# A change to a kernel

A Trainium2 kernel in raw Bass. Each change is traced through the code before it is run; then its result is given, and at the end why.

## The inputs

From the reference program:

~~~python
D_MODEL = 1024
BATCH = 1
SEQ = 128
DEPTH = 2
DEC_BATCH = 1
DEC_SEQ = 128
PAST_LEN = 128
GRID_W = 64
HD = 64
A_HEADS = 8
A_KV_HEADS = 2
A_GROUP = A_HEADS // A_KV_HEADS
WINDOW = 128
BLK = 128
B_HEADS = 4
B_HD = 64
C_HEADS = 8
C_NOPE = 64
C_ROPE = 32
C_V = 64
Q_LORA = 256
KV_LORA = 128
BRANCH_A = A_HEADS * HD
BRANCH_B = B_HEADS * 2 * B_HD
BRANCH_C = C_HEADS * C_V
IN_SPLITS = (A_HEADS * HD, A_KV_HEADS * HD, A_KV_HEADS * HD,
             B_HEADS * 2 * B_HD, B_HEADS * 2 * B_HD, B_HEADS * 2 * B_HD,
             Q_LORA, KV_LORA, C_ROPE, 3 * D_MODEL)
IN_COLS = sum(IN_SPLITS)
N_EXPERTS = 64
TOP_K = 6
N_GROUPS = 8
TOPK_GROUPS = 4
F_EXPERT = 256
F_SHARED = 256
ROUTED_SCALE = 2.5
QBLK = 128
ROPE_BASE = 10000.0
EPS = 1e-6
NEG = -1e30
kernel_name = "hybrid_diffusion_prefix_trunk_step"
~~~

The reference program's inputs, by name, type and shape:

~~~text
x_prompt: float32 [1, 128, 1024]
x_sample: float32 [1, 128, 1024]
cache_swa_k: float32 [1, 2, 128, 2, 64]
cache_swa_v: float32 [1, 2, 128, 2, 64]
cache_dif_k: float32 [1, 2, 128, 4, 2, 64]
cache_dif_v: float32 [1, 2, 128, 4, 128]
cache_mla_ckv: float32 [1, 2, 128, 128]
cache_mla_kpe: float32 [1, 2, 128, 32]
c: float32 [1, 1024]
c_ctx: float32 [1024]
w_mod: float32 [2, 1024, 6144]
b_mod: float32 [2, 6144]
norm_attn_pre: float32 [2, 1024]
norm_attn_post: float32 [2, 1024]
norm_ffn_pre: float32 [2, 1024]
norm_ffn_post: float32 [2, 1024]
w_in: float32 [2, 1024, 5792]
swa_sink: float32 [2, 8]
dif_lq1: float32 [2, 64]
dif_lk1: float32 [2, 64]
dif_lq2: float32 [2, 64]
dif_lk2: float32 [2, 64]
dif_subln: float32 [2, 128]
mla_q_norm: float32 [2, 256]
mla_w_uq: float32 [2, 256, 768]
mla_kv_norm: float32 [2, 128]
mla_w_ukv: float32 [2, 128, 1024]
w_branch_a: float32 [2, 512, 1024]
w_branch_b: float32 [2, 512, 1024]
w_branch_c: float32 [2, 512, 1024]
w_out: float32 [2, 1024, 1024]
router_w: float32 [2, 1024, 64]
router_bias: float32 [2, 64]
moe_w_gate: float32 [2, 64, 1024, 256]
moe_w_up: float32 [2, 64, 1024, 256]
moe_w_down: float32 [2, 64, 256, 1024]
shared_w_gate: float32 [2, 1024, 256]
shared_w_up: float32 [2, 1024, 256]
shared_w_down: float32 [2, 256, 1024]
~~~

## The kernel

This version passes the check below. Parts that the changes do not touch are left out, as marked.

~~~python
import math
from contextlib import ExitStack
import numpy as np
import concourse.bass as bass
from concourse import mybir
from concourse.bass import ds
F32 = mybir.dt.float32
I32 = mybir.dt.int32
U32 = mybir.dt.uint32
ALU = mybir.AluOpType
ACT = mybir.ActivationFunctionType
X = mybir.AxisListType.X
P = 128
D = 1024
KC = D // P
# ... lines 16 to 20 left out
A_HEADS, A_KV, HD = 8, 2, 64
B_HEADS = 4
C_HEADS, C_NOPE, C_ROPE, C_V = 8, 64, 32, 64
C_QK = C_NOPE + C_ROPE
# ... lines 25 to 35 left out
QA, KA, VA = 0, 512, 640
# ... lines 37 to 46 left out
L_GL01, L_UQ, L_GL, L_BR, L_OUT, L_SH = 34, 36, 37, 47, 53, 57
# ... lines 48 to 51 left out
PREP_JOBS = 25
# ... lines 53 to 57 left out
ATT = [(br, t, g) for br in "ABC" for t, n in ((0, 2), (1, 4)) for g in range(n)]
# ... lines 59 to 61 left out
    half = dim // 4
# ... lines 63 to 77 left out
def constants():
    tables = [np.eye(P, dtype=np.float32), np.ones((P, P), np.float32)]
    tables += rope_tables(HD, P, 0)
    tables += rope_tables(C_ROPE, C_QK, C_NOPE)
# ... lines 82 to 84 left out
    tables.append(np.repeat(T - np.arange(T, dtype=np.float32).reshape(2, P).T, 2, axis=1))
    lam = [[0.8 - 0.6 * math.exp(-0.3 * l), 1.0 - (0.8 - 0.6 * math.exp(-0.3 * l))] for l in range(DEPTH)]
    return np.concatenate(tables, axis=1), np.array(lam, np.float32)
def hybrid_layers(nc, a, o):
    with ExitStack() as ctx:
# ... lines 90 to 93 left out
        PS = ctx.enter_context(nc.psum_tensor("PS", [P, 8, 512], F32))
# ... lines 95 to 97 left out
        cst = {n: const[:, i * P:(i + 1) * P] for i, n in enumerate(CONSTS)}
# ... lines 99 to 109 left out
        sink = sb("sink", [P, A_HEADS])
        nsink = sb("nsink", [P, A_HEADS])
# ... lines 112 to 118 left out
        sinke = sb("sinke", [P, 2, 4])
# ... lines 120 to 146 left out
        w_ukv = view(4192, C_HEADS, C_NOPE + C_V)
# ... lines 148 to 150 left out
        qA = view(8192, 4, T)
# ... lines 152 to 155 left out
        kC = view(14208, C_HEADS, 384)
        vA = view(17280, 3, P)
# ... lines 158 to 164 left out
        lam_in = view(21248, 4, HD)
        lam_t = view(21504, 2, HD)
        qcn = view(21760, 2, T)
        ckvT = view(22272, 384)
# ... lines 169 to 226 left out
        prep_done, prep_ev = sem("prep_done"), sem("prep_ev")
        sink_exp = sem("sink_exp")
        lam_dot, lam_exp = sem("lam_dot"), sem("lam_exp")
        scores_done, negm_ready, prob_exp, prob_ready, prob_tr, probT_ready, pv_done, o_ready = (
            sem("scores_done"), sem("negm_ready"), sem("prob_exp"), sem("prob_ready"), sem("prob_tr"),
# ... lines 232 to 268 left out
        def _(sp):
            passes = sp.alloc_register("sp_passes")
            sp.reg_mov(passes, 0)
            for l in range(DEPTH):
                rounds = sp.snap(l * ROUNDS + sp.snap(passes, min_val=0, max_val=8) * PASS_ROUNDS)
                def load(n, dst, src, base=rounds):
                    sp.wait_ge(ring_free, (base + n // RING_SLOTS) * RING_SLOTS + n % RING_SLOTS + 1)
                    sp.dma_start(dst, src).then_inc(ring_in[n % RING_SLOTS], 16)
# ... lines 277 to 300 left out
            for i, name in enumerate(("y_prompt", "y_prompt", "y_sample", "y_sample")):
# ... lines 302 to 306 left out
        def _(pool):
# ... lines 308 to 315 left out
            for l in range(DEPTH):
# ... lines 317 to 335 left out
                pool.dma_start(st_kpe[:, 0:C_NOPE], at_layer(a["cache_mla_ckv"][0], l)[:, :, 0:C_NOPE].rearrange("o s d -> s (o d)")).then_inc(caches_in, 16)
                pool.dma_start(st_kpe[:, C_NOPE:C_QK], at_layer(a["cache_mla_kpe"][0], l).rearrange("o s d -> s (o d)")).then_inc(caches_in, 16)
                pool.dma_start(vA[:, 2, :], at_layer(a["cache_swa_v"][0], l).rearrange("o s h d -> s (o h d)")).then_inc(caches_in, 16)
# ... lines 339 to 341 left out
                for i, name in enumerate(("dif_lq1", "dif_lq2", "dif_lk1", "dif_lk2")):
                    pool.dma_start(lam_in[:, i, :], at_layer(a[name], l).broadcast_to([P, HD])).then_inc(lam_loaded, 16)
                pool.dma_start(lamc[:], at_layer(a["lam_consts"], l).broadcast_to([P, 2])).then_inc(lam_loaded, 16)
                pool.dma_start(sink[:], at_layer(a["swa_sink"], l).broadcast_to([P, A_HEADS])).then_inc(lam_loaded, 16)
                pool.dma_start(rbias[:], at_layer(a["router_bias"], l).broadcast_to([P, N_EXPERTS])).then_inc(lam_loaded, 16)
                pool.dma_start(w_kvk.rearrange("p k n -> p (k n)"), at_layer(a["w_kvk"], l).rearrange("o p n -> p (o n)")).then_inc(weights_in, 16)
                pool.dma_start(w_ukv.rearrange("p h n -> p (h n)"), at_layer(a["mla_w_ukv"], l).rearrange("o p n -> p (o n)")).then_inc(weights_in, 16)
# ... lines 349 to 351 left out
                pool.dma_start(at_layer(o["swa_v"][0], l).rearrange("o s h d -> s (o h d)"), vA[:, 0, :]).then_inc(state_out, 16)
# ... lines 353 to 357 left out
                pool.wait_ge(prep_ev, l * PREP_JOBS + 14)
# ... lines 359 to 410 left out
        def _(pe):
# ... lines 412 to 421 left out
            for l in range(DEPTH):
# ... lines 423 to 429 left out
                def normalised(call, t, src, bank, frees=0):
                    pe.wait_ge(xn_ready, l * 4 + (2 * call + t + 1))
                    for c in range(KC):
                        last = transpose(PS[:, bank + c // 4, (c % 4) * P:(c % 4 + 1) * P], src[:, t, c * P:(c + 1) * P])
# ... lines 434 to 440 left out
                def mod_batch(batch, frees=0, steps=range(MOD_BATCH)):
                    group, half = divmod(batch, 2)
# ... lines 443 to 455 left out
                def mod_transposes(group, quarters, frees=0):
                    pe.wait_ge(mod_staged, l * 3 + group + 1)
                    for i, q_ in enumerate(quarters):
# ... lines 459 to 476 left out
                def cached_keys():
# ... lines 478 to 481 left out
                    last.then_inc(prep_done, 1)
                    transpose(PS[:, 3, 0:P], st_ka)
                    transpose(PS[:, 3, P:2 * P], st_ckv)
                    transpose(PS[0:C_QK, 3, 2 * P:3 * P], st_kpe).then_inc(prep_done, 1)
# ... lines 486 to 534 left out
                def swap_heads(i, src, job):
                    projected(job)
                    if i > 2:
                        pe.wait_ge(prep_ev, l * PREP_JOBS + i)
                    pe.matmul(PS[:, 7, :], cst["swap_ab"], src, start=True, stop=True).then_inc(prep_done, 1)
                project(4, L_QD[1])
                swap_heads(2, qA[:, :, P:T], 1)
# ... lines 542 to 566 left out
                for k in range(KC):
                    last = pe.matmul(PS[0:C_QK, 0, T:2 * T], w_kvk[:, k, C_NOPE:C_NOPE + C_QK], hT[:, k, :],
# ... lines 569 to 575 left out
                def prep_bank(i):
                    if i >= 5:
                        pe.wait_ge(prep_ev, l * PREP_JOBS + i - 4)
# ... lines 579 to 582 left out
                pe.matmul(PS[0:C_QK, b, P:T], cst["swap_c"][0:C_QK, 0:C_QK], kC[0:C_QK, 0, P:T], start=True, stop=True).then_inc(prep_done, 1)
# ... lines 584 to 586 left out
                last.then_inc(prep_done, 1)
                pe.wait_ge(prep_ev, l * PREP_JOBS + 5)
                pe.wait_ge(sq_ready, l * 2 + 1)
                for c in range(2):
                    last = pe.matmul(PS[:, 7, 0:T], ones, sq_lora[:, c, :], start=(c == 0), stop=(c == 1))
                last.then_inc(ssq_ready, 1)
                project_rows(Z_VD + 1, L_VD[1])
                gate_job(0)
                pe.wait_ge(ssq_read, l * NORMS + 1)
                pe.wait_ge(sq_ready, l * 2 + 2)
                pe.matmul(PS[:, 7, 0:T], ones, sq_lora[:, 2, :], start=True, stop=True).then_inc(ssq_ready, 1)
                gate_job(1)
                arrived(L_UQ)
                pe.wait_ge(mod_read, l * 3 + 3)
                pe.wait_ge(lora_ready, l * 2 + 1)
                w = ring[:, L_UQ % RING_SLOTS, 0:2 * C_HEADS * C_QK].rearrange("p (k n) -> p k n", k=2)
                for i in range(4):
                    b = prep_bank(7 + i)
                    for h in range(2):
                        for k in range(2):
                            last = pe.matmul(PS[0:C_QK, b, h * T:(h + 1) * T], w[:, k, (2 * i + h) * C_QK:(2 * i + h + 1) * C_QK],
                                             qcn[:, k, :], start=(k == 0), stop=(k == 1))
                            if i == 0 and h == 0 and k == 0:
                                release(last)
                    last.then_inc(prep_done, 1)
                project(Z_GL + 2, L_GL)
                for i in range(2):
                    b = prep_bank(11 + i)
                    pe.wait_ge(prep_ev, l * PREP_JOBS + 9 + 2 * i)
                    pe.matmul(PS[0:C_QK, b, :], cst["swap_c"][0:C_QK, 0:C_QK], qC[0:C_QK, 4 * i:4 * i + 4, P:T],
                              start=True, stop=True).then_inc(prep_done, 1)
                pe.wait_ge(lora_ready, l * 2 + 2)
                b = prep_bank(13)
                transpose(PS[:, b, 0:P], kA[:, 0:P])
                transpose(PS[:, b, P:2 * P], ckvT[:, 0:P])
                transpose(PS[:, b, 2 * P:2 * P + C_QK], kC[0:C_QK, 0, 0:P], C_QK).then_inc(prep_done, 1)
# ... lines 623 to 629 stand in the diff
                              start=True, stop=True).then_inc(prep_done, 1)
                def scores(u):
                    br, t, g = ATT[u]
# ... lines 633 to 647 stand in the diff
                            h = (n // 2) * g + j
                            last = pe.matmul(PS[:, b + m, j * kn:(j + 1) * kn], qB[HD * m:HD * (m + 1), h, q0:q0 + P],
                                             kB[HD * m:HD * (m + 1), h, k0:k0 + kn], start=True, stop=True)
                        else:
                            h = n * g + i
                            last = pe.matmul(PS[:, b, i * kn:(i + 1) * kn], qC[0:C_QK, h, q0:q0 + P],
                                             kC[0:C_QK, h, k0:k0 + kn], start=True, stop=True)
                    last.then_inc(scores_done, 1)
                def transposes(u):
                    br = ATT[u][0]
                    pe.wait_ge(prob_ready, l * UNITS + u + 1)
                    if u >= 1:
                        pe.wait_ge(probT_ready, l * UNITS + u)
                    for i in range(2 if br == "B" else 4):
                        last = transpose(PS[:, 6, i * P:(i + 1) * P], prob[:, u % 2, i * P:(i + 1) * P])
                    last.then_inc(prob_tr, 1)
                def weighted_values(u):
                    br, t, g = ATT[u]
                    pe.wait_ge(probT_ready, l * UNITS + u + 1)
                    if u >= 1:
                        pe.wait_ge(o_ready, l * UNITS + u)
                    heads = (2 if t == 0 else 1) if br == "B" else (4 if t == 0 else 2)
                    for kt in range(t + 1):
                        for i in range(heads):
# ... lines 672 to 678 stand in the diff
                                v = vC[:, tile, h * C_V:(h + 1) * C_V]
                            if br == "B":
# ... lines 681 to 687 stand in the diff
                            else:
                                last = pe.matmul(out, v, weights, start=(kt == 0), stop=(kt == t), skip_group_check=True)
                    last.then_inc(pv_done, 1)
                def branch_part(j, n):
                    half, jj = divmod(j, 4)
                    b = BRANCH_BANKS[j % 3]
                    src, br = ((qA, 0), (qC, 2), (qB, 1))[n]
                    if n == 0 and j >= 3:
                        pe.wait_ge(merged_ready, l * KC + j - 2)
                    if jj == 0:
                        arrived(L_BR + 3 * half + br)
                    w = wide(L_BR + 3 * half + br)
                    for k in range(4):
                        last = pe.matmul(PS[:, b + n // 2, (n % 2) * T:(n % 2 + 1) * T], w[:, k, jj * P:(jj + 1) * P], src[:, k, :],
                                         start=(k == 0), stop=(k == 3))
                        if n == 0 and k == 0 and jj == 0:
                            release(last, 1 if half == 0 else 3)
                    if n == 2:
                        last.then_inc(branch_done, 1)
                for s in range(UNITS + 2):
                    if s < UNITS:
                        scores(s)
                    if s // 2 + 4 < 12:
                        gate_job(s // 2 + 4, (s % 2,))
                    if s == UNITS - 1:
                        pe.wait_ge(z_ev, l * projections_out(Z_JOBS - 1) + projections_out(Z_GL + 11))
                        branch_part(0, 0)
                    if s == UNITS:
                        branch_part(1, 0)
                    if 1 <= s <= UNITS:
                        transposes(s - 1)
                    if s >= 2:
                        weighted_values(s - 2)
                pe.wait_ge(od_scaled, l + 1)
# ... lines 722 to 773 left out
                def shared_gate_up(t, steps=range(KC)):
                    for k in steps:
                        if t == 0 and k % 4 == 0:
                            arrived(L_SH + k // 4)
                        last = pe.matmul(PS[:, 2 + t, :], h2T[:, k, t * P:(t + 1) * P], wide(L_SH + k // 4)[:, k % 4, :],
                                         start=(k == 0), stop=(k == KC - 1))
                        if t == 1 and k == 4:
                            release(last)
                    if k == KC - 1:
                        last.then_inc(shared_gu, 1)
                def shared_transposes(t):
                    pe.wait_ge(shared_hid, l * 2 + t + 1)
                    for f in range(2):
                        last = transpose(PS[:, 2 + t, f * P:(f + 1) * P], sh_rows[:, t, f * P:(f + 1) * P])
                        if t == 0 and f == 0:
                            release(last)
                    last.then_inc(shid_tr, 1)
                def shared_down(t, parts=range(2)):
                    if t == 0:
                        arrived(L_SH + 2)
                    pe.wait_ge(shid_ready, l * 2 + t + 1)
                    pe.wait_ge(htok_ready, l * 4 + 2 * t + 2)
                    for half in parts:
                        for f in range(2):
                            last = pe.matmul(PS[:, 4 + 2 * t + half, :], shid[:, f, t * P:(t + 1) * P],
                                             down_slot(L_SH + 2)[:, f, half * HALF:(half + 1) * HALF],
                                             start=(f == 0), stop=(f == 1), skip_group_check=True)
                    return last
                pe.wait_ge(rw_in, (l + 1) * 16)
                router(0, frees=2)
                for half in range(2):
                    token_rows(0, half)
                shared_gate_up(0, range(6))
                normalised(1, 1, xn2, 6)
                shared_gate_up(0, range(6, 7))
                logits(0)
                router(1)
                shared_gate_up(0, range(7, KC))
# ... lines 812 to 818 stand in the diff
                r0 = N_EXPERTS
                pe.matmul(PS[:, 0, r0:r0 + 2], ahead, sel[:, 0, 0:2], start=True, stop=True, skip_group_check=True)
                pe.matmul(PS[:, 0, r0 + 2:r0 + 4], ahead, sel[:, 1, 0:2], start=True, stop=False, skip_group_check=True)
                pe.matmul(PS[:, 0, r0 + 2:r0 + 4], ones, sel[:, 0, 0:2], start=False, stop=True, skip_group_check=True).then_inc(ranks_done, 1)
# ... lines 823 to 829 stand in the diff
                    last.then_inc(first_done, 1)
                    for t in range(2):
                        last = pe.matmul(PS[:, 1, 2:4], first_hot[:, t, :], h2x[:, t, D:D + 2], start=(t == 0), stop=(t == 1), skip_group_check=True)
                    last.then_inc(first_done, 1)
                shared_transposes(0)
                pe.wait_ge(gw_ready, l + 1)
                pe.wait_ge(first_hot_ready, pe.snap(before_l + l) * 4 + 4)
                first_tokens()
                shared_down(0, range(1))
                shared_transposes(1)
                shared_down(0, range(1, 2))
                release(shared_down(1))
                pe.wait_ge(npass_ready, l + 1)
                apart(pe)
                npass = pe.value_load(npass_i[0:1, 0:1], min_val=1, max_val=4)
                with pe.Fori(0, npass) as p:
                    q = pe.snap(before_l + p)
                    base = pe.snap(q * PASS_ROUNDS)
                    done = pe.snap(q * N_EXPERTS)
                    pairs = pe.snap(q * PAIRS)
                    pe_gathers = [pe.snap(q * (16 * len(range(i, PAIRS, XG)))) for i in range(XG)]
                    def transpose_lists():
                        pe.wait_ge(list_ready, q + 1)
                        apart(pe)
                        for e in range(2):
                            last = pe.matmul(PS[e * CAP:(e + 1) * CAP, 2, 0:PAIRS], lists, ident[0:N_EXPERTS, e:N_EXPERTS:2],
                                             start=True, stop=True)
                        last.then_inc(list_tr, 1)
                    def gate_up(g):
                        if g:
                            pe.wait_ge(xe_ready, done + (2 * g + 2))
                        for k in range(KC):
                            if g == 0 and k % 4 == 0:
                                pe.wait_ge(xe_ready, done + (k // 4 + 1))
                            for e in range(2):
# ... lines 865 to 871 stand in the diff
                                                 start=(k == 0), stop=(k == KC - 1), skip_group_check=True)
                                if e == 0 and (k == 4 or (k == 0 and g >= 1)):
                                    release(last, 2)
                        last.then_inc(gu_done, 1)
                    def transpose_hidden(g):
                        pe.wait_ge(hid_ready, done + (2 * g + 2))
                        for f in range(2):
                            last = transpose(PS[:, 0, f * P:(f + 1) * P], hid_rows[:, f * P:(f + 1) * P])
                            if f == 0 and g == 0:
                                release(last, 2)
                        last.then_inc(hid_tr, 1)
                    def down(g):
                        arrived_pair(6 * g + 4, base)
                        pe.wait_ge(hidT_ready, pairs + (g + 1))
                        if g >= 1:
                            pe.wait_ge(og_ready, done + 2 * g)
                        for half in range(2):
                            if g == 0 and half:
                                pe.wait_ge(xe_ready, done + 4)
                            for f in range(2):
                                for e in range(2):
                                    w = down_slot(6 * g + 4 + e)
                                    last = pe.matmul(PS[e * CAP:(e + 1) * CAP, 2 + half, :], hid[:, f, e * CAP:(e + 1) * CAP],
                                                     w[:, f, half * HALF:(half + 1) * HALF], start=(f == 0), stop=(f == 1), skip_group_check=True)
                            last.then_inc(down_done, 1)
                    def transpose_inputs(g, half, frees=0):
                        bank = 3 if g <= 1 and half else 1
                        if half == 0:
                            pe.wait_ge(xg_in[g % XG], pe_gathers[g % XG] + 16 * (g // XG + 1))
                        if g >= 1 and not (g == 1 and half):
                            pe.wait_ge(xe_ready, done + (2 * g + half))
                        for c in range(4):
                            last = transpose(PS[:, bank, c * P:(c + 1) * P], xg[:, g % XG, (4 * half + c) * P:(4 * half + c + 1) * P])
                            if c == 0 and frees:
# ... lines 906 to 948 left out
        def _(act):
# ... lines 950 to 957 left out
            for l in range(DEPTH):
                before_l = act.snap(passes, min_val=0, max_val=8)
                def squares(dst, src):
                    act.activation(dst, src, ACT.Square).then_inc(sq_ready, 1)
                def sum_of_squares(i, src, junk):
                    act.activation(junk, src, ACT.Square, accum_out=sums[:, i:i + 1]).then_inc(sum_done, 1)
# ... lines 964 to 973 left out
                for t in range(2):
                    for half, cols in enumerate(HALVES):
# ... lines 976 to 987 left out
                for j in range(2):
                    act.activation(qA[:, 2 * j:2 * j + 2, :], halves(projected(j)), ACT.Copy).then_inc(z_ev, 1)
                b = projected(2)
                act.activation(kA[:, 0:T], b[:, 0:T], ACT.Copy).then_inc(z_ev, 1)
                act.activation(vA[:, 0:2, :], halves(b[:, T:2 * T]), ACT.Copy).then_inc(z_ev, 1)
                for j in (3, 4):
                    if j == 4:
                        stage_mod(1)
                    act.activation(qB[:, 2 * j - 6:2 * j - 4, :], halves(projected(j)), ACT.Copy).then_inc(z_ev, 1)
                for j in (5, 6):
                    act.activation(kB[:, 2 * j - 10:2 * j - 8, 0:T], halves(projected(j)), ACT.Copy).then_inc(z_ev, 1)
                act.wait_ge(lam_dot, l + 1)
                act.activation(lame[:, 0:2], lame[:, 2:4], ACT.Exp).then_inc(lam_exp, 1)
                act.activation(qcT, halves(projected(Z_QC)), ACT.Copy).then_inc(z_ev, 1)
                b = projected(Z_KVC)
                act.activation(kvcT, b[:, 0:T], ACT.Copy).then_inc(z_ev, 1)
                act.activation(kC[0:C_QK, 0, 0:T], b[0:C_QK, T:2 * T], ACT.Copy).then_inc(z_ev, 1)
                act.wait_ge(z_ev, l * projections_out(Z_JOBS - 1) + projections_out(Z_KVC))
                squares(sq_lora[:, 0:2, :], qcT)
                squares(sq_lora[:, 2, :], kvcT)
                stage_mod(2)
                for j in range(2):
                    act.activation(vB[:, 0:2, j * T:(j + 1) * T], halves(projected(Z_VD + j)), ACT.Copy).then_inc(z_ev, 1)
                def gate_tanh(g):
                    act.activation(gates[:, 2 * g:2 * g + 2, :], halves(projected(Z_GL + g)), ACT.Tanh, scale=0.5).then_inc(z_ev, 1)
                act.wait_ge(post_sums, l + 1)
                for g in range(4):
                    if g == 2:
                        act.wait_ge(rows_out, (l + 1) * MOD_BATCH * 16)
                    gate_tanh(g)
                def exponentiate(u):
                    br, t, g = ATT[u]
                    act.wait_ge(negm_ready, l * UNITS + u + 1)
                    b = 2 + 2 * (u % 2)
                    n, kn = (4, P) if t == 0 else (2, 2 * P)
                    if u >= 2:
                        act.wait_ge(prob_tr, l * UNITS + u - 1)
                    if br == "A":
# ... lines 1026 to 1032 stand in the diff
                def copy_probT(u):
                    n = 2 if ATT[u][0] == "B" else 4
                    act.wait_ge(prob_tr, l * UNITS + u + 1)
                    if u >= 2:
                        act.wait_ge(pv_done, l * UNITS + u - 1)
                    act.activation(probT[:, u % 2, 0:n * P], PS[:, 6, 0:n * P], ACT.Copy).then_inc(probT_ready, 1)
                def square_differences(u):
                    br, t, g = ATT[u]
                    act.wait_ge(o_ready, l * UNITS + u + 1)
                    for i in (2 * g, 2 * g + 1) if t == 0 else (B_HEADS + g,):
                        if i:
                            act.wait_ge(od_sum, l * 2 * B_HEADS + i)
                        act.activation(od_sq, od[:, i, :], ACT.Square, accum_out=od_ssq[:, i:i + 1]).then_inc(od_sum, 1)
                act.wait_ge(prep_ev, l * PREP_JOBS + PREP_JOBS)
                for s in range(UNITS + 1):
                    if s < UNITS:
                        exponentiate(s)
                    if s % 2 == 1 and s // 2 + 4 < 12:
                        gate_tanh(s // 2 + 4)
                    if s >= 1:
                        copy_probT(s - 1)
                    if 10 <= s <= 15:
                        square_differences(s - 4)
                for i in range(2):
                    act.wait_ge(od_tr, l * 2 + i + 1)
                    act.activation(qB[:, 2 * i:2 * i + 2, :], halves(bank(4 + i)), ACT.Copy, scale=subl[:, 0:1]).then_inc(od_ready, 1)
                act.wait_ge(state_out, (l + 1) * 6 * 16)
                def branch_sums(t, parts=(0, 1)):
                    for half in parts:
                        cols = HALVES[half]
                        act.wait_ge(wout_done, l * 4 + 2 * t + half + 1)
                        sum_of_squares(4 + 4 * t + half, bank(4 + 2 * t + half), xn2[:, t, cols])
                def residual_sums(t):
                    for half, cols in enumerate(HALVES):
                        act.wait_ge(x1_ready, l * 4 + 2 * t + half + 1)
# ... lines 1068 to 1133 left out
                for t in range(2):
                    for half, cols in enumerate(HALVES):
# ... lines 1136 to 1139 left out
        def _(dve):
# ... lines 1141 to 1162 left out
            for l in range(DEPTH):
# ... lines 1164 to 1167 left out
                def rstd(n, src, channels, scratch, eps=EPS):
                    var, y, t = scratch
                    dve.wait_ge(ssq_ready, l * NORMS + n + 1)
                    ve.tensor_scalar(var, src, 1.0 / channels, eps, ALU.mult, ALU.add).then_inc(ssq_read, 1)
# ... lines 1172 to 1208 left out
                def take_gains(i, t, rows, rows_in):
                    dve.wait_ge(postb_in, (l * 2 + rows_in) * 2 * 16)
                    for half, cols in enumerate(HALVES):
                        dve.wait_ge(sum_done, l * SUMS + 2 * i + half + 1)
                        step.add(ve.tensor_tensor(rows[:, t, cols], PS[:, 4 + 2 * t + half, :], postb[:, t, cols], ALU.mult))
                def add_rows(r, t, rows, done):
                    for half, cols in enumerate(HALVES):
# ... lines 1216 to 1232 left out
                def mod_add(group, halves):
                    dve.wait_ge(mod_tr, l * 3 + group + 1)
                    src = PS[:, (1, 5, 6)[group], :].rearrange("p (a b g r) -> p a g b r", a=2, b=2, g=4)
                    for a_ in halves:
# ... lines 1237 to 1239 left out
                        ins = ve.tensor_tensor(dst, src[:, a_, :, :, 0:2], bias, ALU.add)
# ... lines 1241 to 1253 left out
                def prep(i):
                    dve.wait_ge(prep_done, l * PREP_JOBS + i + 1)
                    return PS[:, 7 if 2 <= i <= 4 else 2 + i % 5, :]
                b = prep(0)
                ve.tensor_copy(kB[:, :, T:T + P], b.rearrange("p (h s) -> p h s", h=4)).then_inc(prep_ev, 1)
                b = prep(1)
                step(ve.tensor_copy(kA[:, T:T + P], b[:, 0:P]))
                step(ve.tensor_copy(ckvT[:, T:T + P], b[:, P:2 * P]))
                ve.tensor_copy(kC[C_NOPE:C_QK, :, T:T + P], per_column(b[C_NOPE:C_QK, 2 * P:3 * P], [C_ROPE, C_HEADS, P], 1)).then_inc(prep_ev, 1)
                dve.wait_ge(lam_loaded, (l + 1) * 7 * 16)
                step(ve.tensor_scalar(nsink[:], sink[:], -1.0, None, ALU.mult))
# ... lines 1265 to 1272 left out
                def rotate_heads(i, dst):
                    b = prep(i).rearrange("p (h s) -> p h s", h=4)
                    rotate(dst[:, :, P:T], b, per_column(cst["cos_ab"], [P, 4, P], 1), per_column(cst["sin_ab"], [P, 4, P], 1), rope4).then_inc(prep_ev, 1)
                    dve.wait_ge(prep_ev, l * PREP_JOBS + i + 1)
                rotate_heads(2, qA)
# ... lines 1278 to 1286 left out
                    ins = ve.scalar_tensor_tensor(out=post_sb[:, i, :], in0=post_sb[:, i, :], scalar=ROOT_SCALE, in1=post_pack[:, 2 * i + 1, :],
                                                  op0=ALU.mult, op1=ALU.mult)
                    if i == 0:
                        step(ins)
                    else:
                        ins.then_inc(post_sums, 1)
                dve.wait_ge(lam_exp, l + 1)
                step(ve.tensor_tensor(lame[:, 2:3], lame[:, 1:2], lame[:, 0:1], ALU.subtract))
                step(ve.tensor_tensor(lame[:, 3:4], lame[:, 2:3], lamc[:, 0:1], ALU.subtract))
                b = prep(5)
                step(rotate(kA[:, P:T], b[:, 0:P], cst["cos_ab"], cst["sin_ab"], rope_t[:, 0:P]))
                rk = slice(C_NOPE, C_QK)
                step(rotate(kC[rk, 0, P:T], b[rk, P:T], cst["cos_c"][rk, :], cst["sin_c"][rk, :], rope_t[rk, P:T]))
                ve.tensor_copy(kC[rk, 1:C_HEADS, 0:T], kC[rk, 0:1, 0:T].broadcast_to([C_ROPE, C_HEADS - 1, T])).then_inc(prep_ev, 1)
                b = prep(6)
                ve.tensor_copy(state[:, 0:512], b).then_inc(prep_ev, 1)
                r = rstd(0, PS[:, 7, 0:T], Q_LORA, norm_scratch(19968, T))
                step(ve.scalar_tensor_tensor(out=qcn[:, 0, :], in0=qcT[:, 0, :], scalar=parT[:, 64:65], in1=r, op0=ALU.mult, op1=ALU.mult))
                ve.scalar_tensor_tensor(out=qcn[:, 1, :], in0=qcT[:, 1, :], scalar=parT[:, 65:66], in1=r, op0=ALU.mult, op1=ALU.mult).then_inc(lora_ready, 1)
                dve.wait_ge(lora_ready, l * 2 + 1)
                r = rstd(1, PS[:, 7, 0:T], KV_LORA, norm_scratch(19968, T))
                ve.scalar_tensor_tensor(out=ckvT[:, 0:T], in0=kvcT, scalar=parT[:, 66:67], in1=r, op0=ALU.mult, op1=ALU.mult).then_inc(lora_ready, 1)
                dve.wait_ge(lora_ready, l * 2 + 2)
                for i in range(4):
                    b = prep(7 + i)
                    ve.tensor_copy(qC[0:C_QK, 2 * i:2 * i + 2, :], b[0:C_QK, :].rearrange("p (h t) -> p h t", h=2)).then_inc(prep_ev, 1)
                dve.wait_ge(prep_ev, l * PREP_JOBS + 11)
                qk = slice(0, C_QK)
                for i in range(2):
                    b = prep(11 + i)[qk].rearrange("p (h s) -> p h s", h=4)
                    rotate(qC[qk, 4 * i:4 * i + 4, P:T], b, per_column(cst["cos_c"][qk, :], [C_QK, 4, P], 1),
                           per_column(cst["sin_c"][qk, :], [C_QK, 4, P], 1), rope4[qk]).then_inc(prep_ev, 1)
                    dve.wait_ge(prep_ev, l * PREP_JOBS + 12 + i)
                b = prep(13)
                step(ve.tensor_copy(state[:, 512:768], b[:, 0:2 * P]))
# ... lines 1322 to 1328 stand in the diff
                def row_maxima(u):
                    br, t, g = ATT[u]
                    dve.wait_ge(scores_done, l * UNITS + u + 1)
                    b = 2 + 2 * (u % 2)
# ... lines 1333 to 1347 stand in the diff
                    br, t, g = ATT[u]
                    n, kn = (4, P) if t == 0 else (2, 2 * P)
                    dve.wait_ge(prob_exp, (l * UNITS + u + 1) * 4)
                    s, r = psums[:, u % 2, 0:n], prec[:, u % 2, 0:n]
                    if br == "A":
                        dve.wait_ge(sink_exp, l * 6 + u + 1)
                        step(ve.tensor_tensor(s, s, sinke[:, u % 2, 0:n], ALU.add))
                    step(ve.reciprocal(r, s))
                    if br == "B":
                        step(ve.tensor_scalar(r[:, n // 2:n], r[:, n // 2:n], lame[:, 3:4], None, ALU.mult))
                    pr = prob[:, u % 2, :].rearrange("p (i k) -> p i k", k=kn)
                    ins = ve.tensor_tensor(pr, pr, per_column(r, [P, n, kn], 2), ALU.mult)
                    if br == "B":
                        step(ins)
                        ins = ve.tensor_tensor(prob[:, u % 2, 0:T], prob[:, u % 2, 0:T], prob[:, u % 2, T:2 * T], ALU.add)
                    ins.then_inc(prob_ready, 1)
                def heads_out(u):
                    br, t, g = ATT[u]
                    dve.wait_ge(pv_done, l * UNITS + u + 1)
                    q_ = {"A": qA, "C": qC}.get(br)
                    if br == "B":
                        if t == 0 and g == 0:
                            dve.wait_ge(state_out, (l + 1) * 6 * 16)
                        i, n = t * B_HEADS + (2 - t) * g, 2 - t
                        ins = ve.tensor_copy(od[:, i:i + n, :], PS[:, 7, 0:n * P].rearrange("p (h d) -> p h d", h=n))
                    elif t == 0:
                        ins = ve.tensor_copy(q_[:, 2 * g:2 * g + 2, 0:P], PS[:, 7, 0:T].rearrange("p (h s) -> p h s", h=2))
                    else:
                        ins = ve.tensor_copy(q_[:, g, P:T], PS[:, 7, 0:P])
                    ins.then_inc(o_ready, 1)
                for s in range(UNITS + 3):
                    late = s >= UNITS - 2
                    if s < UNITS and not late:
                        row_maxima(s)
# ... lines 1382 to 1461 left out
                def first_tokens():
                    for j in range(4):
                        t, e = divmod(j, 2)
# ... lines 1465 to 1525 left out
                            pstep(ve.tensor_scalar(ranks[:], ranks[:], float(CAP), None, ALU.add))
                            first_tokens()
                    first_row(uses + 1)
                    assert pstep.n == PASS_STEPS, pstep.n
                dve.reg_add(passes, passes, npass)
                step = Chain(tail_step, l * TAIL_STEPS)
                for t in range(2):
                    take_gains(6 + t, t, moe_scaled, 2)
                r = both_roots(6)
                for t in range(2):
                    add_rows(r[:, t:t + 1], t, moe_scaled, x_ready)
                assert step.n == TAIL_STEPS, step.n
def rows_by_partition(w):
    rows, n = w.shape[-2:]
    lead = w.shape[:-2]
    v = w.reshape(*lead, rows // P, P, n)
    return np.ascontiguousarray(np.moveaxis(v, -3, -2)).reshape(*lead, P, rows // P * n)
def pack_blocks(w):
    out = np.zeros((DEPTH, LOADS, P, 2048), np.float32)
    for l in range(DEPTH):
        def put(n, matrix):
            packed = rows_by_partition(matrix)
            out[l, n, :, :packed.shape[-1]] = packed
        for batch in range(6):
            for b in range(MOD_BATCH):
                put(L_MOD[batch] + b, w["w_mod"][l][256 * b:256 * (b + 1), 1024 * batch:1024 * (batch + 1)])
        w_in = w["w_in"][l]
        for j in range(2):
            heads = [w_in[:, QA + 256 * (m % 2) + HD * (2 * j + m // 2):][:, :HD] for m in range(4)]
            put(L_QA[j], np.concatenate(heads, axis=1))
        for n, c0 in ((L_KVA, KA), (L_QD[0], QD), (L_QD[1], QD + 256), (L_KD[0], KD), (L_KD[1], KD + 256),
                      (L_VD[0], VD), (L_VD[1], VD + 256), (L_QC, QC)):
            put(n, w_in[:, c0:c0 + 256])
        for j in range(2):
            put(L_GL01 + j, w_in[:, GL + 256 * j:GL + 256 * (j + 1)])
# ... lines 1561 to 1569 stand in the diff
                put(L_OUT + 2 * half + rows, w["w_out"][l][512 * rows:512 * rows + 512, 512 * half:512 * half + 512])
            put(L_SH + rows, gate_up[512 * rows:512 * rows + 512])
        put(L_SH + 2, w["shared_w_down"][l])
    return out
def pack_post(w):
    out = np.zeros((DEPTH, MOD_BATCH, 32, 4, T), np.float32)
    rows = (w["b_mod"][:, 2 * D:3 * D], w["norm_attn_post"], w["b_mod"][:, 5 * D:6 * D], w["norm_ffn_post"])
    for i, row in enumerate(rows):
        out[:, :, 0:2, i, :] = row.reshape(DEPTH, MOD_BATCH, 1, T)
    return out.reshape(DEPTH, P, 4 * T)
def pack_experts(w):
    gate_up = np.concatenate([w["moe_w_gate"], w["moe_w_up"]], axis=3)
    gate_up = gate_up.reshape(DEPTH, N_EXPERTS, 2, 4, P, 2 * F_EXPERT).transpose(0, 1, 2, 4, 3, 5).reshape(DEPTH, N_EXPERTS, 2, P, 2048)
    down = rows_by_partition(w["moe_w_down"]).reshape(DEPTH, N_EXPERTS, 1, P, 2048)
    parts = np.concatenate([gate_up, down], axis=2).reshape(DEPTH, PAIRS, 2, 3, P, 2048)
    return np.ascontiguousarray(parts.transpose(0, 1, 3, 4, 2, 5)).reshape(DEPTH, PAIRS, 3, P, 4096)
_INS = ["x_prompt", "x_sample", "cache_swa_k", "cache_swa_v", "cache_dif_k", "cache_dif_v", "cache_mla_ckv",
        "cache_mla_kpe", "c", "c_ctx", "b_mod", "norm_attn_pre", "norm_ffn_pre",
        "swa_sink", "dif_lq1", "dif_lk1", "dif_lq2", "dif_lk2", "dif_subln", "mla_q_norm",
        "mla_kv_norm", "mla_w_ukv", "router_bias"]
_OUTS = {"y_prompt": (1, P, D), "y_sample": (1, P, D), "swa_k": (1, DEPTH, P, A_KV, HD), "swa_v": (1, DEPTH, P, A_KV, HD),
         "dif_k": (1, DEPTH, P, B_HEADS, 2, HD), "dif_v": (1, DEPTH, P, B_HEADS, 2 * HD), "ckv": (1, DEPTH, P, KV_LORA),
         "kpe": (1, DEPTH, P, C_ROPE)}
def kernel(**inputs):
    import concourse.bacc as bacc
    from concourse.bass_utils import run_bass_kernel_spmd
    nc = bacc.Bacc("TRN2", target_bir_lowering=False, num_devices=1)
    tables, lams = constants()
    arrays = {name: np.ascontiguousarray(inputs[name]) for name in _INS}
    arrays["consts"], arrays["lam_consts"] = tables, lams
    weights = {name: np.asarray(v) for name, v in inputs.items()}
    arrays["post_pack"] = pack_post(weights)
    arrays["blocks"], arrays["expert_blocks"] = pack_blocks(weights), pack_experts(weights)
    arrays["w_kvk"] = rows_by_partition(weights["w_in"][:, :, KVC:KVC + KV_LORA + C_ROPE])
    arrays["w_router"] = rows_by_partition(weights["router_w"])
# ... lines 1605 to 1610 left out
~~~

## The check

Each version is built for the chip and then run in the instruction-level simulator with its race detector on. The run must end, and the outputs must be finite and agree with the reference within bounds. A version can fail by a data race, a semaphore race, a deadlock, NaN or inf, wrong values, a read of memory that it has not written, or a refusal by the build. The simulator fills memory that was never written with NaN and refuses most reads of bytes that still belong to an earlier tile.

## Change 1, to the kernel above

~~~diff
--- before.py
+++ after.py
@@ -623,7 +623,8 @@
                 gate_job(3)
                 for h in range(C_HEADS):
                     b = prep_bank(14 + h)
-                    pe.matmul(PS[0:C_NOPE, b, 0:384], w_ukv[:, h, 0:C_NOPE], ckvT, start=True, stop=True).then_inc(prep_done, 1)
+                    odd = h % 2 * C_NOPE
+                    pe.matmul(PS[odd:odd + C_NOPE, b, 0:384], w_ukv[:, h, 0:C_NOPE], ckvT, start=True, stop=True).then_inc(prep_done, 1)
                 for t in range(3):
                     b = prep_bank(22 + t)
                     pe.matmul(PS[:, b, :], ckvT[:, t * P:(t + 1) * P], w_ukv[:, :, C_NOPE:C_NOPE + C_V],
@@ -633,15 +634,15 @@
                     b = 2 + 2 * (u % 2)
                     q0, k0, kn = t * P, t * P, P + t * P
                     if u < 2:
-                        pe.wait_ge(prep_ev, l * PREP_JOBS + (21, 23)[u])
+                        pe.wait_ge(prep_ev, l * PREP_JOBS + (22, 24)[u])
                     else:
                         pe.wait_ge(prob_exp, (l * UNITS + u - 1) * 4)
                     n = 4 if t == 0 else 2
                     for i in range(n):
                         if br == "A":
-                            h = n * g + i
-                            kv, c = h // 4, h % 4
-                            last = pe.matmul(PS[:, b, i * kn:(i + 1) * kn], qA[HD * kv:HD * (kv + 1), c, q0:q0 + P],
+                            j, kv = divmod(i, 2)
+                            c = (n // 2) * g + j
+                            last = pe.matmul(PS[:, b + kv, j * kn:(j + 1) * kn], qA[HD * kv:HD * (kv + 1), c, q0:q0 + P],
                                              kA[HD * kv:HD * (kv + 1), k0:k0 + kn], start=True, stop=True)
                         elif br == "B":
                             j, m = divmod(i, 2)
@@ -672,7 +673,7 @@
                             h = heads * g + i
                             tile = kt + t
                             if br == "A":
-                                v = vA[:, tile, (h // 4) * HD:(h // 4 + 1) * HD]
+                                v = vA[:, tile, (i % 2) * HD:(i % 2 + 1) * HD]
                             elif br == "B":
                                 v = vB[:, tile, h * P:(h + 1) * P]
                             else:
@@ -681,7 +682,7 @@
                                 out = PS[:, 7, i * P:(i + 1) * P]
                             else:
                                 out = PS[HD * (i % 2):HD * (i % 2) + HD, 7, (i // 2) * P:(i // 2 + 1) * P]
-                            blk = i * (t + 1) + kt
+                            blk = (i % 2 * (heads // 2) + i // 2 if br == "A" else i) * (t + 1) + kt
                             weights = probT[:, u % 2, blk * P:(blk + 1) * P]
                             if br == "B":
                                 last = pe.matmul(out, weights, v, start=(kt == 0), stop=(kt == t), skip_group_check=True)
@@ -812,7 +813,7 @@
                 logits(1)
                 for half in range(2):
                     token_rows(1, half)
-                shared_gate_up(1, range(5))
+                shared_gate_up(1, range(6))
                 pe.wait_ge(sel_ready, l + 1)
                 pe.matmul(PS[:, 0, 0:N_EXPERTS], ones, sel[:, 0, :], start=True, stop=False)
                 pe.matmul(PS[:, 0, 0:N_EXPERTS], ones, sel[:, 1, :], start=False, stop=True)
@@ -823,7 +824,7 @@
                 for t in range(2):
                     last = transpose(PS[0:N_EXPERTS, 1, P + t * P:P + (t + 1) * P], sel[:, t, :])
                 last.then_inc(keys_tr, 1)
-                shared_gate_up(1, range(5, KC))
+                shared_gate_up(1, range(6, KC))
                 def first_tokens():
                     for t in range(2):
                         last = pe.matmul(PS[:, 1, 0:2], first_hot[:, t, :], tok_column[:, 2 * t:2 * t + 2], start=(t == 0), stop=(t == 1))
@@ -865,7 +866,7 @@
                                 n = 6 * g + 2 * (k // 4) + e
                                 if k % 4 == 0 and e == 0:
                                     arrived_pair(n, base)
-                                if g == 0 and k == 2 and e == 0:
+                                if g == 0 and k == 3 and e == 0:
                                     transpose_lists()
                                 w = ring[:, n % RING_SLOTS, :].rearrange("p (k c) -> p k c", k=4)
                                 last = pe.matmul(PS[e * CAP:(e + 1) * CAP, 0, :], xe[:, k, e * CAP:(e + 1) * CAP], w[:, k % 4, :],
@@ -1026,7 +1027,7 @@
                         act.activation(sinke[:, u % 2, 0:n], sinke[:, u % 2, 0:n], ACT.Exp).then_inc(sink_exp, 1)
                     for i in range(n):
                         m, j = divmod(i, n // 2)
-                        src = PS[:, b + m, j * kn:(j + 1) * kn] if br == "B" else PS[:, b, i * kn:(i + 1) * kn]
+                        src = PS[:, b + m, j * kn:(j + 1) * kn] if br in "AB" else PS[:, b, i * kn:(i + 1) * kn]
                         act.activation(prob[:, u % 2, i * kn:(i + 1) * kn], src, ACT.Exp,
                                        scale=(C_QK if br == "C" else HD) ** -0.5, bias=negm[:, u % 2, i:i + 1],
                                        accum_out=psums[:, u % 2, i:i + 1]).then_inc(prob_exp, 4 // n)
@@ -1322,7 +1323,8 @@
                 ve.tensor_copy(state[:, 768:800], b[:, 2 * P + C_NOPE:2 * P + C_QK]).then_inc(prep_ev, 1)
                 for h in range(C_HEADS):
                     b = prep(14 + h)
-                    ve.tensor_copy(kC[0:C_NOPE, h, :], b[0:C_NOPE, 0:384]).then_inc(prep_ev, 1)
+                    odd = h % 2 * C_NOPE
+                    ve.tensor_copy(kC[0:C_NOPE, h, :], b[odd:odd + C_NOPE, 0:384]).then_inc(prep_ev, 1)
                 for t in range(3):
                     b = prep(22 + t)
                     ve.tensor_copy(vC[:, t, :], b).then_inc(prep_ev, 1)
@@ -1333,15 +1335,16 @@
                     n, kn = (4, P) if t == 0 else (2, 2 * P)
                     scale = (C_QK if br == "C" else HD) ** -0.5
                     m = negm[:, u % 2, 0:n]
-                    if br == "B":
+                    if br in "AB":
                         s = PS[:, b:b + 2, 0:(n // 2) * kn].rearrange("p m (j k) -> p m j k", k=kn)
                         step(ve.reduce_max(m.rearrange("p (m j) -> p m j", m=2), s, X))
                     else:
                         step(ve.reduce_max(m, PS[:, b, :].rearrange("p (i k) -> p i k", k=kn), X))
                     if br == "A":
-                        ns = nsink[:, n * g:n * g + n]
+                        ns = nsink[:].rearrange("p (m c) -> p m c", m=2)[:, :, (n // 2) * g:(n // 2) * (g + 1)]
+                        m, e = (v.rearrange("p (m j) -> p m j", m=2) for v in (m, sinke[:, u % 2, 0:n]))
                         step(ve.scalar_tensor_tensor(out=m, in0=m, scalar=-scale, in1=ns, op0=ALU.mult, op1=ALU.min))
-                        ve.tensor_tensor(sinke[:, u % 2, 0:n], m, ns, ALU.subtract).then_inc(negm_ready, 1)
+                        ve.tensor_tensor(e, m, ns, ALU.subtract).then_inc(negm_ready, 1)
                     else:
                         ve.tensor_scalar(m, m, -scale, None, ALU.mult).then_inc(negm_ready, 1)
                 def normalise(u):
@@ -1561,9 +1564,10 @@
         put(L_UQ, w["mla_w_uq"][l])
         for j in range(10):
             put(L_GL + j, w_in[:, GL + 256 * (j + 2):GL + 256 * (j + 3)])
+        by_slots = w["w_branch_a"][l].reshape(A_KV, A_HEADS // A_KV, HD, -1).swapaxes(0, 1).reshape(A_HEADS * HD, -1)
         for half in range(2):
-            for b, name in enumerate(("w_branch_a", "w_branch_b", "w_branch_c")):
-                put(L_BR + 3 * half + b, w[name][l][:, 512 * half:512 * half + 512])
+            for b, matrix in enumerate((by_slots, w["w_branch_b"][l], w["w_branch_c"][l])):
+                put(L_BR + 3 * half + b, matrix[:, 512 * half:512 * half + 512])
         gate_up = np.concatenate([w["shared_w_gate"][l], w["shared_w_up"][l]], axis=1)
         for rows in range(2):
             for half in range(2):
~~~

### Trace

1. The diff, in order.
- Key expansion: head h writes `PS[odd:odd + C_NOPE, b, 0:384]`, with odd = 0 or 64. It uses prep banks and `prep_done`.
- `scores`: the first two waits become 22 and 24. Branch A now walks (j, kv) and writes bank `b + kv`.
- `weighted_values`: `v` comes from `i % 2`, and `blk` is permuted for A.
- `shared_gate_up(1, …)` is split at 6 instead of 5.
- `transpose_lists()` moves from k == 2 to k == 3.
- `exponentiate`: A reads two banks, as B does.
- Prep 14..21: the vector copy reads from partition `odd`.
- `row_maxima`: A reduces over two banks, with `nsink` and `sinke` viewed as (m, j).
- `pack_blocks`: the rows of `w_branch_a` are reordered.

2. Key expansion, write side. `prep_bank(14 + h)` waits for `prep_ev` at l*25 + 10 + h, and the bank is 2 + i % 5 as `prep` reads it. Job 14 (h=0) goes to bank 6, job 17 (h=3, odd) to bank 4 and job 21 (h=7) to bank 3. Job 17 waits for 13 events, so job 12, the previous user of bank 4, has been read. The stationary operand has 64 columns and K is 128, so the output at partitions 64..127 is column tile 64, a legal start. The 384 fp32 columns fit a bank.

Question: do partitions 96..127 of bank 4 hold something still being read? Jobs 7 and 12 wrote only 0..95 there. The earlier printed user of the whole bank is the previous layer's `take_gains`, whose results feed the x that this layer normalises. That read is long past by data dependence. Bank 6's mod use is covered by `pe.wait_ge(mod_read, l * 3 + 3)` before job 7.

3. Key expansion, read side. `ve.tensor_copy(kC[0:C_NOPE, h, :], b[odd:odd + C_NOPE, 0:384])` has one PSUM input starting at partition 64 and one SBUF output starting at 0. Both starts are quadrant boundaries and both spans are 64. The Trainium skill's VectorE page treats differing start quadrants of input and output as a reason to hold an instruction, not as an error. Its hang rule needs two SBUF tensor inputs, and this copy has none. The same 64 channels are read that job 14 + h wrote; `odd` has the same formula on both sides. The destination is unchanged, so kC's rope rows 64..95 stay intact.

4. First waits of `scores`. Unit 0 now writes banks 2 and 3. The last prep users are job 20 (2 + 0 = 2) and job 21 (bank 3), so 22 events are needed and 22 are waited for. Unit 1 writes banks 4 and 5; jobs 22 and 23 use these, so 24 is right. Job 24 holds bank 6, which neither unit touches.

Can the larger waits hang? All 25 prep matmuls are issued before `scores(0)`, and the vector queue serves them without any printed wait on scores. The counts arrive.

5. Later units. u = 2 writes banks 2 and 3 after `prob_exp` reaches (l*18 + 1)*4, which means unit 0's exponentials are finished. They waited for `negm_ready`, so unit 0's maxima are finished too. u = 5 uses 4 and 5 after unit 3. u = 6 (B) already used b and b + 1. Gate jobs run alongside through s = 15, in the time when B units hold 2..5 and banks 6 and 7 serve transposes and values; the body of `project` is left out, but its banks must already avoid 2..5 there. So banks 3 and 5 are not newly contested.

6. Row tiles. kv = 0 contracts partitions 0..63 and kv = 1 contracts 64..127, which are two row tiles. The PSUM page forbids different row tiles writing one bank at once. kv = 0 always goes to b and kv = 1 to b + 1, so consecutive matmuls of a unit do not meet in a bank. Neighbouring units use the other pair.

7. Head indices by hand, t=0, g=1: n = 4, i = 0..3 gives (j,kv) = (0,0),(0,1),(1,0),(1,1) and c = 2, 2, 3, 3. Columns j*128 end at 256. For t=1, g=3: n = 2, j = 0, c = 3, columns 0..256. `qA` holds head kv*4 + c at partitions 64*kv, slot c: in `pack_blocks`, m % 2 picks the 256-column half and 2j + m // 2 the slot. All eight heads occur once per t.

8. Softmax order. `exponentiate` takes slot i as (m, j) = divmod(i, n // 2), from bank b + m, column j*kn. `row_maxima` reduces `PS[:, b:b + 2, …]` into negm as (m j), the same slot order.

Does the sink match? `nsink` viewed (m=2, c=4), sliced c in 2g..2g+1 for t=0 or g alone for t=1, gives head m*4 + c. Then m becomes min(-scale*max, -sink), and e = m + sink, in slot order. The generator's outer tuple is evaluated with the old `m` before the assignment, so both views are right. Shapes are [P,2,n//2] throughout, including n//2 = 1. All operands there are SBUF tensors starting at partition 0. `normalise` adds sinke to psums in the same order, and `sink_exp` still counts one per A unit. `step` orders the in-place chain as before.

9. Values. For t=0, heads = 4: i = 0,1,2,3 gives blk = 0, 2, 1, 3; slot kv*2 + j with kv = i % 2, j = i // 2. For t=1, heads = 2: i = 0 gives blk = kt, i = 1 gives 2 + kt; slot 1's two key tiles are blocks 2 and 3 of the transposed row. The conditional expression binds as a whole inside its parentheses, so B and C keep i. `v` is kv = i % 2, and output goes to partitions 64*(i % 2), column block j. For t=1 the two accumulating groups lie in different quadrants, so their start clears do not touch each other.

10. Overwriting of `qA`. `heads_out` writes slots 2g..2g+1, columns 0..127 (t=0), or slot g, columns 128..255 (t=1). Does a later unit still read these? Unit 0 reads slots 0, 1 and writes 0, 1; unit 1 reads 2, 3; t=1 units read the other columns. Each unit destroys only its own queries, after `pv_done`, which lies behind its scores. This is stricter than the old mapping.

11. Branch weights. Output of head kv*4 + c lies at slot c, partition 64*kv + d, so row c*128 + kv*64 + d of the packed matrix must be original row (kv*4 + c)*64 + d. `reshape(2, 4, HD, -1).swapaxes(0, 1)` produces exactly that. The b order remains A, B, C and the column slices are unchanged.

12. Shared split. `release(last)` at t == 1, k == 4 lies in the first chunk either way; `arrived` occurs only at t == 0. The extra k = 5 matmul goes to bank 3 while the sel matmuls use banks 0 and 1. The final k = 7 increment is in the second call.

13. `transpose_lists` at k == 3. Between k = 2 and k = 3 the queue has only gate_up matmuls without waits; the next wait, `xe_ready` at k = 4, remains after it. It writes bank 2 while gate_up accumulates in bank 0. One transfer per pass remains, so `list_tr` counts hold and no cycle is added.

14. Weighing. No fault was found: slots, sinks, value blocks and weight rows agree, and the bank waits rise with the second bank. The riskiest new access is unit 0's write to bank 3, closed by `(22, 24)[u]`; next is the copy from partition 64 to partition 0, whose starts are aligned. The forecast is that the version passes.

Verdict before the run: it passes the check (chance of passing: 93 in 100).

### Result

The version passed the check.

## Why change 1 passed

A near version failed with a data race:

~~~text
PsumBankConflict: PSUM bank conflict (core 0): PE WRITE(PS) and the earlier DVE READ(PS) both use PSUM bank 3, partitions 64-95, and nothing orders them: the earlier instruction is DVE instruction #113 and engine PE is only synchronized with DVE instructions through #112.
Prior Instruction I-10306 : DVE TensorCopy wait:S[prep_done]>=22 out=[dt.float32@region_set+16896:[[23936, 64], [1, 384]]] in=[dt.float32@PS_set+263680:[[4096, 64], [1, 384]]]  update:S[prep_ev]++1
[cut]
~~~

From that version to this one:

~~~diff
--- before.py
+++ after.py
@@ -635,5 +635,5 @@
                     q0, k0, kn = t * P, t * P, P + t * P
                     if u < 2:
-                        pe.wait_ge(prep_ev, l * PREP_JOBS + (21, 23)[u])
+                        pe.wait_ge(prep_ev, l * PREP_JOBS + (22, 24)[u])
                     else:
                         pe.wait_ge(prob_exp, (l * UNITS + u - 1) * 4)
~~~

The easiest place to break was the first two score units. In branch A each unit now writes two banks, through `PS[:, b + kv, j * kn:(j + 1) * kn]`: unit 0 takes banks 2 and 3, unit 1 takes 4 and 5. From job 5 on the prep jobs sit in bank `2 + i % 5`, so job 20 was last in bank 2, job 21 in bank 3, job 22 in bank 4 and job 23 in bank 5. The line `(22, 24)[u]` makes the tensor queue wait until jobs 21 and 23 have been read.

The near version kept `(21, 23)[u]`. Its message names the copy that waits `S[prep_done]>=22`, which is job 21. The input offset 263680 is 64 * 4096 + 3 * 512: partition 64, bank 3. PE was ordered through DVE instruction #112 only, so its write to bank 3 is likely unit 0's kv = 1 score. Unit 1 against job 23 in bank 5 has the same gap there; not run.

In the old kernel branch A wrote only bank `b`, 2 then 4, so 21 and 23 sufficed.

The rule stands in the message and in the PSUM page: two engines on one bank and quadrant must be ordered. For the chip the page says the hardware does not arbitrate.

The trace in hindsight. Step 4 decided it: banks 2 and 3 need 22 events, banks 4 and 5 need 24, and both recount correctly. Step 14 named the same access as the riskiest. Recounted, one sentence is false: step 3 says that the VectorE page holds an instruction because its input and output start in different quadrants. The page compares an input's start quadrant with that of the last input from the same memory, and an output's with that of the last output to it, never input with output. The conclusion of step 3 stands, since a hold is no error and the copy has no two SBUF inputs.

Step 2's remark on bank 4's earlier users and step 5's on the gate jobs' banks rested on left-out lines; the clean run shows no unordered access there in the simulator. The slot, sink, value-block and weight-row matches of steps 7 to 11 are supported by outputs within bounds.

To carry over. When a matmul group spreads from one PSUM bank to two, find the last earlier reader of the added bank and raise the wait to the count that this reader's completion gives, for each first user separately.
